# A change to a kernel

A Trainium2 kernel in raw Bass. Each change is traced through the code before it is run; then its result is given, and at the end why.

## The inputs

From the reference program:

~~~python
D_MODEL = 1024
BATCH = 1
SEQ = 256
DEPTH = 1
GLA_HEADS = 4
GLA_DK = D_MODEL // 16
GLA_DV = D_MODEL // 8
GLA_LOWRANK = 16
GLA_TAU = 16.0
GLA_CHUNK = 64
MOBA_HEADS = 4
MOBA_DH = 128
MOBA_BLOCK = 256
MOBA_TOPK = 3
MOBA_QCHUNK = 32
NUM_BUCKETS = 32
MAX_DISTANCE = 128
MAX_EXACT = NUM_BUCKETS // 2
D_FF = 2816
FFN_RES = 0.5
EPS = 1e-6
N_MOD = 9
GLA_QK_W = GLA_HEADS * GLA_DK
GLA_V_W = GLA_HEADS * GLA_DV
MOBA_W = MOBA_HEADS * MOBA_DH
IN_SIZES = (GLA_QK_W, GLA_QK_W, GLA_V_W, GLA_LOWRANK, GLA_V_W, MOBA_W, MOBA_W, MOBA_W, D_MODEL, D_MODEL)
IN_WIDTH = sum(IN_SIZES)
DEPTH_2 = 2
HEAD_DIM = 64
CONV_CH = 256
CONV_WIDTH = 3
HGRN_HEADS = 4
HGRN_DK = 64
HGRN_DV = 64
HGRN_QK = HGRN_HEADS * HGRN_DK
HGRN_WIDTH = HGRN_HEADS * HGRN_DV
CHUNK = 64
FOX_HEADS = 8
FOX_WIDTH = FOX_HEADS * HEAD_DIM
Q_BLOCK = 128
MIX_WIDTH = CONV_CH + HGRN_WIDTH + FOX_WIDTH
MIX_IN = sum(MIX_IN_SIZES)
MASK_VALUE = -1e30
_drawn_inputs = setup_inputs
def setup_inputs(seed=0):
    out = dict(first_inputs(seed))
    for name, value in second_inputs(seed + 1).items():
        if name != "x":
            out[name + "_2"] = value
    return out
def setup_inputs(seed=0):
    import zlib
    import numpy as np
    out = dict(_drawn_inputs(seed))
    spreads = {}
    factors = {'b_ada': 4.005,
     'norm_ff1': 4.383,
     'norm_mix': 2.799,
     'b_gla_lr': 5.848,
     'gla_norm': 6.442,
     'norm_ff2': 4.536,
     'ffn1_norm_2': 3.597,
     'hgrn_out_gain_2': 8.0,
     'fox_q_gain_2': 8.0,
     'fox_k_gain_2': 8.0,
     'ffn2_norm_2': 5.39}
    for name, (base, spread) in spreads.items():
        noise = np.random.default_rng([zlib.crc32(name.encode()), seed]).standard_normal(out[name].shape)
        drawn = base * np.exp(spread * noise) if base else spread * noise
        out[name] = __import__('jax').numpy.asarray(drawn.astype(out[name].dtype))
    for name, factor in factors.items():
        out[name] = (out[name] * factor).astype(out[name].dtype)
    return out
~~~

## The kernel

This version passes the check below. Parts that the changes do not touch are left out, as marked.

~~~python
from contextlib import ExitStack
import concourse.bass as bass
from concourse import mybir
import numpy as np
F32 = mybir.dt.float32
F32R = mybir.dt.float32r
U8 = mybir.dt.uint8
ALU = mybir.AluOpType
ACT = mybir.ActivationFunctionType
AX_X = mybir.AxisListType.X
P = 128
T = 256
TT = T // P
# ... lines 14 to 20 left out
LO_LEAD = 2
# ... lines 22 to 31 left out
LIN_FIRST = [3, 2, 2]
TAU = 16.0
GLA_CHUNKS = [("lq", 0, "f"), ("lk", 256, "f"), ("lv0", 512, "t"), ("lv1", 768, "t"),
# ... lines 35 to 44 left out
ATT_DH = [128, 64, 64]
ATT_FIRST = [10, 7, 7]
LIN_DV = [128, 64, 64]
Q_AT, K_AT = 4, 6
LIN_AT = [0, 2, 2]
def chunk_columns():
    cols, first = [], {}
    def add(name, counts):
        first[name] = len(cols)
        cols.extend(counts)
    def ffn(i):
        add(f"up{i}", [SLOT] * KF)
        add(f"down{i}", [KF // 2 * P] * (2 * KD))
    ffn(0)
    add("in0", [SLOT] * len(GLA_CHUNKS))
    add("branch", [KD * P] * KD)
    add("out0", [SLOT] * 4)
    ffn(1)
    for layer in (1, 2):
        ffn(2 * layer)
        add(f"in{layer}", [SLOT] * len(MIX_CHUNKS))
        add(f"out{layer}", [SLOT] * 4)
        ffn(2 * layer + 1)
    return cols, first
def att_slot(m, s, side):
    if m == 0:
        return s - ATT_FIRST[m] if side else None
    return 2 * (s - ATT_FIRST[m]) + side
# ... lines 73 to 90 left out
C_N = 512
# ... lines 92 to 115 left out
def build(nc, a, out):
    with ExitStack() as ctx:
        ctx.enter_context(nc.allow_non_contiguous_dma(reason="two vectors of a few elements"))
        def sb(name, shape, dt=F32):
            return ctx.enter_context(nc.sbuf_tensor(name, shape, dt))
        def sem(name):
            return ctx.enter_context(nc.semaphore(name))
        raw = sb("raw", [P, RING, SLOT])
        early = ExitStack()
        ada_early = early.enter_context(nc.sbuf_tensor("ada_early", [P, KD, 2 * D], F32))
        early.close()
        whi = sb("whi", [P, RING, SLOT], F32R)
        wlo = sb("wlo", [P, RING, SLOT], F32R)
        h = sb("h", [P, KD, T])
        u = sb("u", [P, KD, T])
        uhi = sb("uhi", [P, KD, T], F32R)
        ulo = sb("ulo", [P, KD, T], F32R)
        work = sb("work", [P, 4, T])
# ... lines 134 to 140 stand in the diff
        place_of_in_turn.close()
        in_turn = sb("in_turn", [P, 2 * PIECE])
        ada_raw = in_turn[:].rearrange("p (a c) -> p a c", a=2)
        qz = in_turn[:].rearrange("p (a t) -> p a t", t=T)
        const = sb("const", [P, C_N])
        ones = sb("ones", [P, P])
        vec_a = sb("vec_a", [P, P])
        vec_b = sb("vec_b", [P, P])
        c_act = sb("c_act", [P, KD])
        mod = sb("mod", [P, ADA])
        gain = sb("gain", [P, 3, KD])
        half = sb("half", [P, 2 * KD])
        eps = sb("eps", [P, 1])
        zero8 = sb("zero8", [P, KD])
        half8 = sb("half8", [P, KD])
        sumsq = sb("sumsq", [P, T])
        place_of_sq = ExitStack()
        negc_parts = place_of_sq.enter_context(nc.sbuf_tensor("negc_parts", [P, T], F32R))
        place_of_sq.close()
        sq = sb("sq", [P, T])
        stage = sq[:].rearrange("p (a c) -> p a c", a=2)
        rstd = sb("rstd", [P, T + TT])
        gain_f = sb("gain_f", [P, KD])
        wlr = sb("wlr", [P, KD, GLR_N])
        wff = sb("wff", [P, 2, KD, FF_N])
# ... lines 166 to 172 stand in the diff
        lb = sb("lb", [P, 8])
        lbt = sb("lbt", [P, 12])
        st_max = sb("st_max", [P, 2, 8])
        scratch = nc.dram_tensor("bias_by_distance", [4, 384], F32)
        intra = sb("intra", [P, 8, P])
        level_mask = sb("level_mask", [P, len(LEVELS) - 1, P], U8)
        toe = sb("toe", [P, 4, T])
        toe_row = toe[0:4, 0:2].rearrange("p a t -> p (a t)")[:, 0:384]
        rstd_f, sumsq_f, sq_f = toe[:, 0], toe[:, 1], toe[:, 2]
        qk_sq = toe
        hidden = ExitStack()
        hhi = hidden.enter_context(nc.sbuf_tensor("hhi", [P, KF, T], F32R))
        hlo = hidden.enter_context(nc.sbuf_tensor("hlo", [P, KF, T], F32R))
        hidden.close()
        lv = sb("lv", [P, TT, 512])
        place_of_aq_ak = ExitStack()
        mix_hi = place_of_aq_ak.enter_context(nc.sbuf_tensor("mix_hi", [P, KD, T], F32R))
        place_of_aq_ak.close()
        aq = sb("aq", [P, 4, T])
        ak = sb("ak", [P, 4, T])
        av = sb("av", [P, TT, 512])
        gat = sb("gat", [P, 20, T])
        lq, lk = gat[:, 16:18], gat[:, 18:20]
        mask_in = gat[:].rearrange("p a t -> p (a t)")[:, 0:(len(LEVELS) - 1) * P]
        early_sum = gat[:, 4:12].rearrange("p a t -> p (a t)")
        piece_sums = [intra[:].rearrange("p a c -> p (a c)")] * 5 + [gat[:, 12:16].rearrange("p a t -> p (a t)")] * 2
        bcum = sb("bcum", [P, 2, T])
        xqk = sb("xqk", [P, 2, 2, T])
# ... lines 201 to 206 stand in the diff
        ps_turn = ctx.enter_context(nc.psum_tensor("ps_turn", [P, 512], F32))
        acc = psum[0:2]
        ps_stat, ps_mod = psum[2], psum[3]
        ident = const[:, C_IDENT:C_IDENT + P]
        anti = const[:, C_ANTI:C_ANTI + P]
        same_head = const[:, C_HEAD:C_HEAD + P]
        causal = const[:, C_CAUSAL:C_CAUSAL + P]
        def pick(hd):
            return pick_parts[:, hd:hd + 1].to_broadcast([64, P])
        landed = [sem(f"landed{i}") for i in range(RING)]
        hi_ready = sem("hi_ready")
        lo_ready = sem("lo_ready")
        chunk_used = sem("chunk_used")
        evacuated = sem("evacuated")
        silu_ready = sem("silu_ready")
        hid_ready = sem("hid_ready")
# ... lines 223 to 238 left out
        vec_ready = sem("vec_ready")
        c_ready = sem("c_ready")
        x_turned = sem("x_turned")
        x_taken = sem("x_taken")
        mods = sem("mods")
        summed = sem("summed")
        stat = sem("stat")
        rms = sem("rms")
        scaled = sem("scaled")
        u_ready = sem("u_ready")
        uhi_ready = sem("uhi_ready")
        ulo_ready = sem("ulo_ready")
        mixed = sem("mixed")
        pe_glr, dve_glr, pe_z = sem("pe_glr"), sem("dve_glr"), sem("pe_z")
        z_ready = sem("z_ready")
        bcum_ready = sem("bcum_ready")
# ... lines 255 to 260 stand in the diff
        xqk_ready, level_ready, level_taken = sem("xqk_ready"), sem("level_ready"), sem("level_taken")
        lin_ready, lin_taken = sem("lin_ready"), sem("lin_taken")
        lin_sq, lin_stat, lin_rms = sem("lin_sq"), sem("lin_stat"), sem("lin_rms")
        gate_sig = sem("gate_sig")
        f_ready, f_taken, f_log, negc_ready = sem("f_ready"), sem("f_taken"), sem("f_log"), sem("negc_ready")
        scores_ready, max_ready, exp_ready = sem("scores_ready"), sem("max_ready"), sem("exp_ready")
        prob_ready, prob_turned, prob_t_ready = sem("prob_ready"), sem("prob_turned"), sem("prob_t_ready")
        att_ready, att_taken = sem("att_ready"), sem("att_taken")
        toe_psum, toe_sb, toe_out, toe_in = sem("toe_psum"), sem("toe_sb"), sem("toe_out"), sem("toe_in")
        qk_squared, qk_summed, qk_root, qk_normed = sem("qk_squared"), sem("qk_summed"), sem("qk_root"), sem("qk_normed")
        lb_in, lb_exp = sem("lb_in"), sem("lb_exp")
        out_turned, out_taken, stored = sem("out_turned"), sem("out_taken"), sem("stored")
        dve_done, act_done, pool_done = sem("dve_done"), sem("act_done"), sem("pool_done")
        A_C, A_FF1, A_MIX, A_FF2, A_FIN, A_ADA = 0, 8, 16, 24, 32, 40
        A_GLAN, A_BGL, A_HG, A_FQ, A_FK = 112, 113, 115, 117, 119
        B_FF1, B_MIX, B_FF2, B_LB, B_CONV = 0, 16, 32, 48, 52
        A_ROWS, B_ROWS = 121, 64
# ... lines 278 to 293 left out
        later_loads = [
# ... lines 295 to 299 left out
            (fbias[:], a["fox_f_bias_2"].rearrange("l h -> h l")),
        ]
        later_loads += [(prob[0:NUM_BUCKETS, :], a["by_distance"][0:NUM_BUCKETS]),
                        (prob_t[0:4, :], a["by_distance"][NUM_BUCKETS:])]
# ... lines 304 to 334 left out
        def score_bank(m, t):
            return ps_mod if m and t % 2 else ps_score
# ... lines 337 to 363 left out
        def _(sp):
# ... lines 365 to 432 left out
            for tt in range(TT):
                sp.wait_ge(out_taken, 2 * (tt + 1))
                sp.dma_start(out[0, tt * P:(tt + 1) * P], u[:].rearrange("p k t -> p (k t)")[:, tt * D:(tt + 1) * D]
# ... lines 436 to 438 left out
        def _(pool):
# ... lines 440 to 448 left out
            def square_tile(k, first, last):
# ... lines 450 to 453 left out
                ins = nc.gpsimd.tensor_tensor(sumsq[:], sumsq[:], sq[:], ALU.add)
# ... lines 455 to 470 left out
            def final_squares(k):
# ... lines 472 to 475 left out
                if k:
                    link(nc.gpsimd.tensor_tensor(sumsq_f, sumsq_f, sq[:], ALU.add))
# ... lines 478 to 480 left out
            def level_diffs(m, l):
                s = LEVELS[l]
                bl, br = halves(bcum[:], s)
                dl, dr = halves(dec[:, l % 2], s)
                if l == 0:
                    pool.wait_ge(bcum_ready, m + 1)
                elif l >= 2:
                    pool.wait_ge(xqk_ready, m * (len(LEVELS) - 1) + l - 1)
                if s == P:
                    nc.gpsimd.tensor_copy(dr, br)
                    last = bl[:, :, s - 1:s].to_broadcast([P, 2, s])
                    ins = nc.gpsimd.tensor_tensor(dl, last, bl, ALU.subtract)
                else:
                    last = bl[:, :, s - 1:s].to_broadcast([P, 2 * T // (2 * s), s])
                    nc.gpsimd.tensor_tensor(dr, br, last, ALU.subtract)
                    ins = nc.gpsimd.tensor_tensor(dl, last, bl, ALU.subtract)
                ins.then_inc(diffs, 1)
            def level_scale(m, l):
                s = LEVELS[l]
# ... lines 500 to 505 stand in the diff
                nc.gpsimd.tensor_tensor(xr, halves(lq, s)[1], dr, ALU.mult).then_inc(xqk_ready, 1)
            def conv(m):
                x_, c_, b_, y, tmp = gat[:, 4:6], gat[:, 6:8], gat[:, 12:14], u[:, 0:2], gat[:, 10:12]
                pool.wait_ge(evacuated, 2 + UNIT[f"in{m}"] + [name for name, _, _ in MIX_CHUNKS].index("g12") + 1)
                link(nc.gpsimd.tensor_tensor(x_, x_, c_, ALU.mult))
                def tap(w, hp):
                    at = B_CONV + 6 * (m - 1) + 2 * w + hp
                    return vec_b[:, at:at + 1]
                for hp in range(2):
                    link(nc.gpsimd.tensor_scalar(y[:, hp], x_[:, hp], tap(2, hp), 1.0, ALU.mult, ALU.mult))
                for w, back in ((1, 1), (0, 2)):
                    for hp in range(2):
                        link(nc.gpsimd.tensor_scalar(tmp[:, hp], x_[:, hp], tap(w, hp), 1.0, ALU.mult, ALU.mult))
                    link(nc.gpsimd.tensor_tensor(y[:, :, back:T], y[:, :, back:T], tmp[:, :, 0:T - back], ALU.add))
                nc.gpsimd.tensor_tensor(y, y, b_, ALU.mult).then_inc(conv_ready, 1)
            def mixer(m):
                if m:
                    nc.gpsimd.memset(in_turn[:], 0.0).then_inc(qz_clear, 1)
                for s in range(STEPS[m]):
# ... lines 525 to 530 left out
                    l = s - LIN_FIRST[m]
# ... lines 532 to 537 left out
            def affine(name, dst):
                g, b = norm_gain(name)
                i = STATS.index(name)
                for kk in range(4):
                    pool.wait_ge(scaled, 4 * i + kk + 1)
                    for k in (2 * kk, 2 * kk + 1):
                        ins = nc.gpsimd.tensor_scalar(dst[:, k], dst[:, k], g[:, k:k + 1], b[:, k:k + 1],
                                                      ALU.mult, ALU.add)
                    ins.then_inc(u_ready, 1)
            pool.dma_start(const[:], a["shape_constants"]).then_inc(consts, 16)
# ... lines 548 to 576 left out
        def _(act):
# ... lines 578 to 583 left out
            def split_ahead(n, it=0):
                if n + HI_LEAD < len(COLS):
                    split_hi(n + HI_LEAD, it)
# ... lines 587 to 590 left out
            def root_of_mean(name):
# ... lines 592 to 594 left out
                nc.scalar.activation(rstd[:, 0:w], ps_stat[:, 0:w], ACT.Sqrt, bias=eps[:], scale=1.0 / D).then_inc(rms, 1)
# ... lines 596 to 598 left out
            def gained_hi(g, e, k, it=0, per=0, per_e=0):
                act.wait_ge(evacuated, it * per_e + 2 + e + 1)
                nc.scalar.activation(tiles_of(uhi, k, it, per), tiles_of(h, k, it, per), ACT.Identity,
                                     scale=column(g, k, it, per)).then_inc(uhi_ready, 1)
            def final_norms():
                act.wait_ge(stat_f, 1)
                act.wait_ge(mean_f, 1)
                nc.scalar.activation(rstd[:, 0:T], sumsq_f, ACT.Sqrt, scale=1.0 / D).then_inc(rms_f, 1)
                nc.scalar.activation(rstd_f, ps_stat[:, 0:T], ACT.Sqrt, bias=eps[:], scale=1.0 / D).then_inc(rms_f, 1)
            def ffn(i):
                n0, e0 = seg(f"up{i}")
                def step(t, it=0):
                    dst = tiles_of(hhi, t, it, RING)
                    if i < 2:
                        act.wait_ge(chunk_used, it * RING + RING + n0 + t + 1)
                        nc.scalar.activation(silu[:, t % 2], acc[(e0 + t) % 2][:, 0:T], ACT.Silu).then_inc(silu_ready, 1)
                        split_ahead(n0 + t, it)
                        act.wait_ge(evacuated, it * RING + 2 + e0 + t + 1)
                        nc.scalar.copy(dst, hid[:, t % 2]).then_inc(hhi_ready, 1)
                    else:
# ... lines 619 to 621 left out
                        split_ahead(n0 + t, it)
# ... lines 623 to 627 left out
                def down(t, it=0):
                    split_ahead(n0 + t, it)
# ... lines 630 to 636 left out
            def att_exp(m, t):
# ... lines 638 to 643 left out
                for j, (lo, hi) in enumerate(((0, P), (P, 3 * P))):
                    nc.scalar.activation(prob[:, lo:hi], score_bank(m, t)[:, lo:hi], ACT.Exp,
                                         bias=st_max[:, t % 2, 2 + j:3 + j],
                                         accum_out=st_max[:, t % 2, 4 + j:5 + j]).then_inc(exp_ready, 1)
            def lin_root(m, xs, w):
                act.wait_ge(lin_stat, m + 1)
                link(nc.scalar.activation(xs, wide[:, 0:w * T].rearrange("p (k t) -> p k t", t=T), ACT.Ln, bias=eps[:],
                                          scale=1.0 / LIN_DV[m]))
                nc.scalar.activation(xs, xs, ACT.Exp, scale=-0.5).then_inc(lin_rms, 1)
# ... lines 653 to 661 left out
            def mixer(m):
# ... lines 663 to 667 left out
                xs = xqk[:].rearrange("p a b t -> p (a b) t")[:, 0:w]
                ds = dec.rearrange("p a b t -> p (a b) t")[:, 0:w]
                for s in range(steps):
                    if s == LIN_FIRST[m] - 1:
                        if m == 0:
                            act.wait_ge(z_ready, 1)
                        else:
                            act.wait_ge(evacuated, 2 + e0 + 1)
                        link(nc.scalar.activation(t_, z, ACT.Abs))
                        link(nc.scalar.activation(t_, t_, ACT.Exp, scale=-1.0))
                        if m:
                            link(nc.scalar.activation(gat[:, 12:14], z, ACT.Exp, scale=-1.0))
                        nc.scalar.activation(l_, t_, ACT.Ln, bias=1.0).then_inc(l_ready, 1)
                        if m:
                            for hp in range(2):
                                j = 2 * (m - 1) + hp
                                ins = nc.scalar.activation(gat[:, 14 + hp], gat[:, 12 + hp], ACT.Ln, bias=1.0,
# ... lines 685 to 693 stand in the diff
                    if m and s in (Q_AT + 1, K_AT + 1):
                        c = 2 * (m - 1) + (s == K_AT + 1)
                        for half_, ps in enumerate((ps_turn, ps_score)):
                            act.wait_ge(qk_summed, 2 * c + half_ + 1)
                            link(nc.scalar.activation(qk_sq[:, 2 * half_:2 * half_ + 2],
                                                      ps[:].rearrange("p (a t) -> p a t", a=2), ACT.Ln, bias=eps[:],
                                                      scale=1.0 / ATT_DH[m]))
                        nc.scalar.activation(qk_sq[:], qk_sq[:], ACT.Exp, scale=-0.5).then_inc(qk_root, 1)
                    l = s - LIN_FIRST[m]
                    if 0 <= l < len(LEVELS) - 1:
                        c = m * (len(LEVELS) - 1) + l + 1
                        act.wait_ge(diffs, c)
                        nc.scalar.activation(dec[:, l % 2], dec[:, l % 2], ACT.Exp,
                                             scale=1.0 / TAU if m == 0 else 1.0).then_inc(decays, 1)
                    for side in range(2):
                        att_exp(m, att_slot(m, s, side))
                        if side == 0 and s == LIN_OUT[m] + (m == 0):
# ... lines 711 to 714 left out
                    split_ahead(n0 + s)
# ... lines 716 to 729 left out
                if m == 0:
                    n0 = FIRST["branch"]
                    for t in range(KD):
                        split_ahead(n0 + t)
# ... lines 734 to 736 left out
                for t in range(4):
                    split_ahead(n0 + t)
# ... lines 739 to 748 left out
            nc.scalar.activation(lbt[:, 4:8], lbt[:, 0:4], ACT.Exp).then_inc(lb_exp, 1)
# ... lines 750 to 776 left out
        def _(dve):
            link = Chain(dve, dve_done)
            def split_lo(n, it=0):
                cols = COLS[n]
                dve.wait_ge(hi_ready, it * RING + n + 1)
                nc.vector.tensor_tensor(wlo[:, n % RING, 0:cols], raw[:, n % RING, 0:cols],
                                        whi[:, n % RING, 0:cols].bitcast(F32), ALU.subtract).then_inc(lo_ready, 1)
            def split_lo_half(n, side):
                if n >= len(COLS):
                    return
                c = slice(side * COLS[n] // 2, (side + 1) * COLS[n] // 2)
                dve.wait_ge(hi_ready, n + 1)
                ins = nc.vector.tensor_tensor(wlo[:, n % RING, c], raw[:, n % RING, c], whi[:, n % RING, c].bitcast(F32),
                                              ALU.subtract)
                if side:
                    ins.then_inc(lo_ready, 1)
            def split_ahead(n, it=0):
                if n + LO_LEAD < len(COLS):
                    split_lo(n + LO_LEAD, it)
            def split_u(name):
                q = SPLITS.index(name)
                for kk in range(4):
                    s = slice(2 * kk, 2 * kk + 2)
                    dve.wait_ge(uhi_ready, KD * q + 2 * kk + 2)
                    nc.vector.tensor_tensor(ulo[:, s], u[:, s], uhi[:, s].bitcast(F32), ALU.subtract
                                            ).then_inc(ulo_ready, 2)
            def gained_lo(q, g, k, it=0, per=0):
                dve.wait_ge(uhi_ready, it * per + KD * q + k + 1)
                nc.vector.scalar_tensor_tensor(out=tiles_of(ulo, k, it, per), in0=tiles_of(h, k, it, per),
                                               scalar=column(g, k, it, per),
                                               in1=tiles_of(uhi, k, it, per).bitcast(F32),
                                               op0=ALU.mult, op1=ALU.subtract).then_inc(ulo_ready, 1)
            def scale_u(name):
                dve.wait_ge(rms, STATS.index(name) + 1)
                link(nc.vector.reciprocal(rstd[:, 0:T], rstd[:, 0:T]))
# ... lines 812 to 817 left out
            def by_token(n):
                return rstd[:, 0:T].unsqueeze(1).to_broadcast([P, n, T])
            def scale_of(name):
                dve.wait_ge(rms, STATS.index(name) + 1)
                link(nc.vector.reciprocal(rstd[:], rstd[:]))
            def final_norms():
                dve.wait_ge(stat_f, 1)
                link(nc.vector.tensor_scalar(sq_f, ps_stat[:, 0:T], EPS, EPS * EPS * D, ALU.mult, ALU.add))
                nc.vector.tensor_tensor(sumsq_f, ps_stat[:, T:2 * T], sq_f, ALU.add).then_inc(mean_f, 1)
                dve.wait_ge(rms_f, 1)
                link(nc.vector.reciprocal(rstd[:, 0:T], rstd[:, 0:T]))
# ... lines 829 to 835 left out
            def early_sum_step(k, half_=None):
# ... lines 837 to 840 left out
                else:
                    dve.wait_ge(early_step, k - DIRECT)
                    ins = nc.vector.scalar_tensor_tensor(out=early_sum[:, c], in0=ada_early[:, k, c],
                                                         scalar=c_act[:, k:k + 1], in1=early_sum[:, c],
                                                         op0=ALU.mult, op1=ALU.add)
                ins.then_inc(early_step, 1)
            def ada_sum(j, it=0):
# ... lines 848 to 854 left out
                else:
                    dve.wait_ge(ada_step, it * RING + j)
                    ins = nc.vector.scalar_tensor_tensor(out=dst, in0=w, scalar=c_act[:, k:k + 1], in1=dst,
                                                         op0=ALU.mult, op1=ALU.add)
                ins.then_inc(ada_step, 1)
            def group_take(g, it=0):
                lo = (2 + g) * KD
                if isinstance(it, int):
                    dst, bias = mod[:, lo:lo + KD], vec_a[:, A_ADA + lo:A_ADA + lo + KD]
                else:
                    dst = mod[:, bass.ds(it * RING + lo, KD)]
                    bias = vec_a[:, bass.ds(it * RING + A_ADA + lo, KD)]
                dve.wait_ge(mod_ready, it + 2 * (g + 3))
                nc.vector.tensor_tensor(dst, ps_mod[:, 0:KD], bias, ALU.add).then_inc(mod_taken, 1)
            def gain_make(j, at):
                link(nc.vector.tensor_scalar(gain[:, j], mod[:, (3 * j + 1) * KD:(3 * j + 2) * KD], 1.0, None, ALU.add))
                nc.vector.tensor_tensor(gain[:, j], gain[:, j], vec_a[:, at:at + 8], ALU.mult).then_inc(mods, 1)
            def ffn(i):
                n0, e0 = seg(f"up{i}")
                def step(t, it=0):
                    g = it * RING + KF * i + t + 1
                    ps = acc[(e0 + t) % 2]
                    if i < 2:
# ... lines 878 to 880 left out
                        split_ahead(n0 + t, it)
                        if i == 0:
                            ada_sum(2 + t, it)
                    else:
# ... lines 885 to 888 left out
                        split_ahead(n0 + t, it)
# ... lines 890 to 893 left out
                    nc.vector.tensor_tensor(tiles_of(hlo, t, it, RING), src, tiles_of(hhi, t, it, RING).bitcast(F32),
                                            ALU.subtract).then_inc(hlo_ready, 1)
# ... lines 896 to 904 left out
                def down(t, it=0):
                    if t % 2 == 0:
                        split_ahead(n0 + t, it)
                        if i == 0:
                            ada_sum(2 + KF + t, it)
                    else:
# ... lines 911 to 913 left out
                        nc.vector.scalar_tensor_tensor(out=hm, in0=acc[(e0 + m) % 2][:, 0:T], scalar=gm, in1=hm,
                                                       op0=ALU.mult, op1=ALU.add).then_inc(evacuated, 1)
                        if after is not None:
                            gained_lo(SPLITS.index(FOLLOWS[f"down{i}"]), after, m, it, 2)
                        split_ahead(n0 + t, it)
                        if i == 0:
                            ada_sum(2 + KF + t, it)
                turns = 2 * KD // RING - 1 if i else 0
                if turns:
                    with dve.Fori(0, turns) as it:
                        for t in range(RING):
                            down(t, it)
                for t in range(turns * RING, 2 * KD):
                    down(t)
            def log_gates(m):
                z, l_, la, t_ = gat[:, 8:10], gat[:, 6:8], gat[:, 10:12], gat[:, 4:6]
                dve.wait_ge(l_ready, [1, 3, 5][m])
                link(nc.vector.tensor_scalar(la, z, 0.0, None, ALU.min))
                link(nc.vector.tensor_tensor(la, la, l_, ALU.subtract))
                if m:
                    link(nc.vector.tensor_tensor(la, la, gat[:, 14:16], ALU.add))
                    link(nc.vector.tensor_scalar(t_, z, 0.0, None, ALU.max))
                    nc.vector.tensor_tensor(t_, t_, l_, ALU.add).then_inc(kexp_in, 1)
# ... lines 937 to 959 stand in the diff
                    dve.wait_ge(intra_clear, 1)
                if l == 0:
                    ins = nc.vector.tensor_copy(cross[:], wide[:].rearrange("p (a b c) -> p a b c", b=2, c=P)[:, :, 0])
                else:
                    ins = nc.vector.copy_predicated(intra[:], level_mask[:, l - 1].unsqueeze(1).to_broadcast([P, 8, P]),
                                                    wide[:].rearrange("p (a c) -> p a c", c=P))
                ins.then_inc(level_taken, 1)
            def softmax(m, t):
                c = sum(ATT_HEADS[:m]) + t
                st = st_max[:, t % 2]
                ps = score_bank(m, t)
                dve.wait_ge(scores_ready, c + 1)
                nc.vector.reduce_max(st[:, 0:1], ps[:, 0:P], AX_X)
                link(nc.vector.reduce_max(st[:, 1:2], ps[:, P:3 * P], AX_X))
                nc.vector.tensor_scalar(st[:, 2:4], st[:, 0:2], -1.0, None, ALU.mult).then_inc(max_ready, 1)
                dve.wait_ge(exp_ready, 2 * c + 2)
                link(nc.vector.reciprocal(st[:, 6:8], st[:, 4:6]))
# ... lines 977 to 979 left out
            def prob_take(m, t):
                c = sum(ATT_HEADS[:m]) + t
                dve.wait_ge(prob_turned, c + 1)
                nc.vector.tensor_copy(prob_t[:], ps_turn[:, 0:3 * P]).then_inc(prob_t_ready, 1)
# ... lines 984 to 1009 left out
            def take(m, s):
# ... lines 1011 to 1017 left out
                elif name == "lk":
                    dst = lk
# ... lines 1020 to 1033 left out
                else:
                    for tt in range(TT):
                        ins = v.tensor_scalar(dst[:, tt], ps[:, tt], rstd[:, T + tt:T + tt + 1], None, ALU.mult)
# ... lines 1037 to 1054 left out
            def split_mixed_lo(m, pairs):
                q = SPLITS.index("branch" if m == 0 else f"out{m}")
                for kk in pairs:
                    c = slice(2 * kk, 2 * kk + 2)
                    dve.wait_ge(uhi_ready, KD * q + 2 * PAIRS[m].index(kk) + 2)
                    nc.vector.tensor_tensor(mix_lo[:, c], u[:, c], mix_hi[:, c].bitcast(F32), ALU.subtract
                                            ).then_inc(ulo_ready, 2)
            def mixer(m):
                n0, e0 = seg(f"in{m}")
                w = LIN_DV[m] * 4 // P
                lin = u[:, LIN_AT[m]:LIN_AT[m] + w]
                xs = xqk[:].rearrange("p a b t -> p (a b) t")[:, 0:w]
                ds = dec.rearrange("p a b t -> p (a b) t")[:, 0:w]
                for s in range(STEPS[m]):
                    if m == 0 and s < KD:
                        ada_sum(5 * KD + 2 * s)
                        ada_sum(5 * KD + 2 * s + 1)
                    if m == 0 and s == 0:
                        dve.wait_ge(pe_glr, 1)
# ... lines 1074 to 1081 stand in the diff
                        for hp in range(2):
                            ins = nc.vector.tensor_scalar(gat[:, 8 + hp], wide[:, hp * T:(hp + 1) * T],
# ... lines 1084 to 1090 stand in the diff
                        qk_square(m, aq if s == Q_AT else ak)
                    if m and s in (Q_AT + 1, K_AT + 1):
# ... lines 1093 to 1099 stand in the diff
                            nc.vector.tensor_copy(lin, wide[:, 0:w * T].rearrange("p (k t) -> p k t", t=T)
                                                  ).then_inc(lin_taken, 1)
                    take(m, s)
                    l = s - LIN_FIRST[m] - 1
                    if 0 <= l < len(LEVELS):
# ... lines 1105 to 1112 stand in the diff
                        split_mixed_lo(m, range(4))
                if m:
                    split_mixed_lo(m, PAIRS[m][2:3])
                    lin_gate(m, lin, xs, ds)
                    split_mixed_lo(m, PAIRS[m][3:])
                if m == 0:
                    n0, e0 = seg("branch")
                    dve.wait_ge(gate_sig, 2)
                    for t in range(KD):
                        split_ahead(n0 + t)
                        ps = acc[(e0 + t) % 2]
                        dve.wait_ge(chunk_used, RING + n0 + t + 1)
                        nc.vector.tensor_tensor(u[:, t], ps[:, 0:T], gat[:, 4 + t], ALU.mult)
                        ins = nc.vector.tensor_tensor(silu[:, t % 2], ps[:, T:2 * T], gat[:, 12 + t], ALU.mult)
                        ins.then_inc(evacuated, 1)
                        dve.wait_ge(evacuated, 2 + e0 + t + 1)
                        ins = nc.vector.tensor_tensor(u[:, t], u[:, t], silu[:, t % 2], ALU.add)
# ... lines 1130 to 1138 left out
                for t in range(4):
                    split_ahead(n0 + t)
                    dve.wait_ge(chunk_used, RING + n0 + t + 1)
                    ps = acc[(e0 + t) % 2]
                    if m == 0:
                        for j in range(2):
                            g = mod[:, 5 * KD + 2 * t + j:5 * KD + 2 * t + j + 1]
                            ins = nc.vector.scalar_tensor_tensor(out=h[:, 2 * t + j], in0=ps[:, j * T:(j + 1) * T],
                                                                 scalar=g, in1=h[:, 2 * t + j],
                                                                 op0=ALU.mult, op1=ALU.add)
                    else:
                        ins = nc.vector.tensor_tensor(h[:, 2 * t:2 * t + 2], ps[:].rearrange("p (a t) -> p a t", a=2),
                                                      h[:, 2 * t:2 * t + 2], ALU.add)
# ... lines 1152 to 1160 left out
            nc.vector.tensor_tensor(pick_parts[:], const[0:64, C_IDENT:C_IDENT + 8], const[0:64, C_IDENT + 32:C_IDENT + 40],
                                    ALU.add)
# ... lines 1163 to 1165 left out
            nc.vector.tensor_copy(vec_a[:, 0:A_ROWS], ps_score[:, 0:A_ROWS])
            ins = nc.vector.tensor_copy(vec_b[:, 0:B_ROWS], ps_score[:, P:P + B_ROWS])
# ... lines 1168 to 1176 left out
            link(nc.vector.tensor_tensor(lbt[:, 0:2], l0, lbt[:, 8:10], ALU.subtract))
            nc.vector.tensor_tensor(lbt[:, 2:4], l1, lbt[:, 8:10], ALU.subtract).then_inc(lb_in, 1)
            dve.wait_ge(lb_exp, 1)
            link(nc.vector.tensor_tensor(lbt[:, 8:10], lbt[:, 4:6], lbt[:, 6:8], ALU.add))
# ... lines 1181 to 1183 left out
            link(nc.vector.tensor_tensor(lb[:, 0:2], lbt[:, 0:2], lbt[:, 0:2], ALU.subtract))
            link(nc.vector.tensor_tensor(lb[:, 2:4], lbt[:, 0:2], lbt[:, 2:4], ALU.add))
            link(nc.vector.tensor_tensor(lb[:, 2:4], lb[:, 2:4], lbt[:, 0:2], ALU.subtract))
            link(nc.vector.tensor_scalar(lb[:, 0:4], lb[:, 0:4], 0.0, 1.0, ALU.max, ALU.min))
            link(nc.vector.tensor_scalar(lb[:, 4:8], lb[:, 0:4], -1.0, 1.0, ALU.mult, ALU.add))
# ... lines 1189 to 1199 left out
            link(nc.vector.tensor_tensor(mod[:, 0:2 * KD], ps_mod[:, 0:2 * KD], vec_a[:, A_ADA:A_ADA + 2 * KD], ALU.add))
# ... lines 1201 to 1208 left out
            nc.vector.tensor_tensor(toe_row, ps_turn[0:4, 0:384], prob_t[0:4, :], ALU.add
# ... lines 1210 to 1237 left out
        def _(pe):
# ... lines 1239 to 1257 left out
            def token_tiles(n, dst, tiles):
                vh, vl = kview(whi, n % RING, KD, 256), kview(wlo, n % RING, KD, 256)
                for tt in tiles:
                    c = slice(tt * P, (tt + 1) * P)
                    for k in range(KD):
                        d = dst[:, tt * 256:(tt + 1) * 256]
# ... lines 1264 to 1280 left out
            def norm(name):
# ... lines 1282 to 1284 left out
                if i > 2:
                    for tt in range(TT):
                        ins = mm(ps_stat[:, T + tt:T + tt + 1], sumsq[:, tt * P:(tt + 1) * P], ones[:, 0:1],
# ... lines 1288 to 1293 left out
            def ffn(i, stats=None):
# ... lines 1295 to 1306 left out
                with pe.Fori(0, 2 * KD // RING, wide_) as it:
                    for t in range(wide_ * RING):
                        if i == 0 and t == 1:
                            group_sum(2, it)
                        m, side = t // 2, t % 2
                        chunk_in(n0 + t, it)
                        if side == 0:
                            bank_free(e0 + m, it, 2)
                        if t < 2:
                            pe.wait_ge(hlo_ready, KF * i + KF // 2 * (side + 1))
                        vh = kview(whi, (n0 + t) % RING, KF // 2, P)
                        vl = kview(wlo, (n0 + t) % RING, KF // 2, P)
                        for k in range(KF // 2):
                            kk = side * (KF // 2) + k
# ... lines 1321 to 1323 left out
            def level_column(hd, tt):
                return (4 * (hd % 2) + 2 * (hd // 2) + tt) * P
            def level_scores(m, l):
# ... lines 1327 to 1332 left out
                for hd in range(4):
                    r, hp = slice(64 * (hd % 2), 64 * (hd % 2) + 64), hd // 2
                    key = xqk[:, l % 2] if s else lk
                    query = xqk[:, l % 2] if s else lq
                    if l == 0:
                        j = level_column(hd, 0)
                        ins = mm(wide[:, j:j + P], key[r, hp, 0:P], query[r, hp, P:T], start=True, stop=True)
                    else:
                        for tt in range(TT):
                            c = slice(tt * P, (tt + 1) * P)
                            j = level_column(hd, tt)
                            ins = mm(wide[:, j:j + P], key[r, hp, c], query[r, hp, c], start=True, stop=True)
                ins.then_inc(level_ready, 1)
            def lin_out(m):
                dv = LIN_DV[m]
                pe.wait_ge(level_taken, (m + 1) * len(LEVELS))
                for hd in range(4):
                    vals = [lv[:, tt, hd * dv:(hd + 1) * dv] for tt in range(TT)]
# ... lines 1351 to 1356 left out
                    mm(dst[:, P:T], vals[0], cross[:, j // 2], start=True, stop=False)
# ... lines 1358 to 1367 left out
            def att_scores(m, t):
# ... lines 1369 to 1378 left out
                if m and t == 0:
                    pe.wait_ge(qk_normed, m)
                    pe.wait_ge(negc_ready, m)
                for dst, qs, n in ((ps[:, 0:P], slice(0, P), P), (ps[:, P:3 * P], slice(P, T), T)):
# ... lines 1383 to 1385 left out
                    else:
                        mm(dst, pick(t), negc_parts[0:64, 0:n], start=False, stop=False)
# ... lines 1388 to 1397 left out
            def att_out(m, t):
# ... lines 1399 to 1403 left out
                vals = [av[:, tt, t * dh:(t + 1) * dh] for tt in range(TT)]
                r = slice(0, P) if m == 0 else slice(64 * (t % 2), 64 * (t % 2) + 64)
                dst = ps_stat[r, T:2 * T]
                mm(dst[:, 0:P], vals[0], prob_t[:, 0:P], start=True, stop=True)
                mm(dst[:, P:T], vals[0], prob_t[:, P:2 * P], start=True, stop=False)
                mm(dst[:, P:T], vals[1], prob_t[:, 2 * P:3 * P], start=False, stop=True).then_inc(att_ready, 1)
# ... lines 1410 to 1418 left out
            def qk_stat(m, j):
                c = 2 * (m - 1) + j
                for half_, ps in enumerate((ps_turn, ps_score)):
# ... lines 1422 to 1424 left out
            def mixer(m):
                n0, e0 = seg(f"in{m}")
                waits = KD * SPLITS.index(f"in{m}")
                if m:
                    pe.wait_ge(evacuated, e0 + 2)
                    pe.wait_ge(wff_ready, 2)
                    for k in range(KD):
                        ins = mm(ps_score[0:FF_N, 0:T], wff[:, m - 1, k], h[:, k], start=k == 0, stop=k == KD - 1)
                    ins.then_inc(f_ready, 1)
                    norm(f"in{m}")
                for s in range(STEPS[m]):
# ... lines 1436 to 1440 left out
                    for side in range(2):
                        if IN_CHUNKS[m][s][2] == "t":
                            ins = token_tiles(n0 + s, dst, [side])
                        else:
                            ins = feature_tiles(n0 + s, dst, [side], 256, KD, waits if s == 0 else None)
                        if side:
                            ins.then_inc(chunk_used, 1)
                        att_phase(m, att_slot(m, s, side))
                        if m and side == 0 and s == LIN_OUT[m]:
                            lin_out(m)
                    if m == 0 and s == 0:
# ... lines 1452 to 1455 left out
                        for hp in range(2):
                            ins = mm(wide[:, hp * T:(hp + 1) * T], wgl[:, hp * P:(hp + 1) * P], glr,
# ... lines 1458 to 1461 left out
                    l = s - LIN_FIRST[m] - 1
# ... lines 1463 to 1509 left out
            nc.tensor.transpose(ps_score[:, 0:A_ROWS], stage[0:A_ROWS, 0], const[0:A_ROWS, C_IDENT:C_IDENT + A_ROWS])
            nc.tensor.transpose(ps_score[:, P:P + B_ROWS], stage[0:B_ROWS, 1],
                                const[0:B_ROWS, C_IDENT:C_IDENT + B_ROWS]).then_inc(turned_a, 1)
            pe.wait_ge(x_in, 16)
            xt = u[:].rearrange("p k t -> p (k t)")
            for k in range(KD):
                if k >= 2:
                    pe.wait_ge(x_taken, k - 1)
                for tt in range(TT):
                    at = k % 2 * 512 + tt * P
                    ins = nc.tensor.transpose(wide[:, at:at + P],
                                              xt[:, tt * D + k * P:tt * D + (k + 1) * P], ident)
# ... lines 1522 to 1547 left out
            for c in range(TT * KD // 4):
                tt, k0 = c // 2, 4 * (c % 2)
                if c >= 2:
                    pe.wait_ge(out_taken, c - 1)
                for k in range(4):
                    at = c % 2 * 512 + k * P
                    ins = nc.tensor.transpose(wide[:, at:at + P], h[:, k0 + k, tt * P:(tt + 1) * P], ident)
# ... lines 1555 to 1575 left out
~~~

## The check

Each version is built for the chip and then run in the instruction-level simulator with its race detector on. The run must end, and the outputs must be finite and agree with the reference within bounds. A version can fail by a data race, a semaphore race, a deadlock, NaN or inf, wrong values, a read of memory that it has not written, or a refusal by the build. The simulator fills memory that was never written with NaN and refuses most reads of bytes that still belong to an earlier tile.

## Change 1, to the kernel above

~~~diff
--- before.py
+++ after.py
@@ -134,7 +134,6 @@
         silu, hid = work[:, 0:2], work[:, 2:4]
         gate_up = work[:].rearrange("p (a b) t -> p a b t", a=2)
         dec = work[:].rearrange("p (a b) t -> p a b t", a=2)
-        f8 = work[0:8]
         glr = work[0:GLR_N, 2]
         place_of_in_turn = ExitStack()
         mix_lo = place_of_in_turn.enter_context(nc.sbuf_tensor("mix_lo", [P, KD, T], F32R))
@@ -166,7 +165,6 @@
         wgl = sb("wgl", [GLR_N, 256])
         rel = sb("rel", [NUM_BUCKETS, 4])
         fbias = sb("fbias", [8, 2])
-        negc = f8[:, 1]
         pick_parts = sb("pick_parts", [64, 8], F32R)
         ident_r = sb("ident_r", [P, P], F32R)
         causal_r = sb("causal_r", [P, P], F32R)
@@ -201,6 +199,8 @@
         cross = sb("cross", [P, 4, P])
         prob = sb("prob", [P, 384])
         prob_t = sb("prob_t", [P, 384])
+        f_gate, f_log1p = [cross[0:8, 2 * i:2 * i + 2].rearrange("p a c -> p (a c)") for i in range(2)]
+        negc = prob_t[0:8, 0:T]
         psum = [ctx.enter_context(nc.psum_tensor(f"bank{i}", [P, 512], F32)) for i in range(4)]
         wide = ctx.enter_context(nc.psum_tensor("wide", [P, 1024], F32))
         ps_score = ctx.enter_context(nc.psum_tensor("ps_score", [P, 512], F32))
@@ -255,6 +255,7 @@
         conv_ready, qz_clear = sem("conv_ready"), sem("qz_clear")
         lin_mixed = sem("lin_mixed")
         stat_f, rms_f, mean_f = sem("stat_f"), sem("rms_f"), sem("mean_f")
+        lk_ready = sem("lk_ready")
         l_ready = sem("l_ready")
         kexp_in, kexp_out = sem("kexp_in"), sem("kexp_out")
         diffs, decays = sem("diffs"), sem("decays")
@@ -500,6 +501,8 @@
                 dl, dr = halves(dec[:, l % 2], s)
                 xl, xr = halves(xqk[:, l % 2], s)
                 pool.wait_ge(decays, m * (len(LEVELS) - 1) + l + 1)
+                if m and l == 0:
+                    pool.wait_ge(lk_ready, 2 * m)
                 if l >= 2:
                     pool.wait_ge(level_ready, m * len(LEVELS) + l - 1)
                 nc.gpsimd.tensor_tensor(xl, halves(lk, s)[0], dl, ALU.mult)
@@ -685,9 +688,9 @@
                                                            scale=lb[:, j:j + 1])
                             ins.then_inc(l_ready, 1)
                             act.wait_ge(f_taken, m)
-                            link(nc.scalar.activation(f8[:, 1], f8[:, 0], ACT.Abs))
-                            link(nc.scalar.activation(f8[:, 1], f8[:, 1], ACT.Exp, scale=-1.0))
-                            nc.scalar.activation(f8[:, 2], f8[:, 1], ACT.Ln, bias=1.0).then_inc(f_log, 1)
+                            link(nc.scalar.activation(negc, f_gate, ACT.Abs))
+                            link(nc.scalar.activation(negc, negc, ACT.Exp, scale=-1.0))
+                            nc.scalar.activation(f_log1p, negc, ACT.Ln, bias=1.0).then_inc(f_log, 1)
                     if m and s == LIN_FIRST[m]:
                         act.wait_ge(kexp_in, m)
                         nc.scalar.activation(lk, t_, ACT.Exp, scale=-1.0).then_inc(kexp_out, 1)
@@ -937,23 +940,22 @@
                 for hp in range(2):
                     for tt in range(TT):
                         v = la[:, hp, tt * P:(tt + 1) * P]
-                        link(nc.vector.tensor_tensor_scan(bcum[:, hp, tt * P:(tt + 1) * P], v, v, 0.0,
-                                                          ALU.add, ALU.bypass))
-                if m:
-                    dve.wait_ge(kexp_out, m)
-                    for hp in range(2):
-                        j = 2 * (m - 1) + hp
-                        link(nc.vector.tensor_scalar(lk[:, hp], lk[:, hp], lb[:, 4 + j:5 + j], None, ALU.mult))
-                    dve.wait_ge(f_log, m)
-                    link(nc.vector.tensor_scalar(f8[:, 0], f8[:, 0], 0.0, None, ALU.min))
-                    link(nc.vector.tensor_tensor(f8[:, 0], f8[:, 2], f8[:, 0], ALU.subtract))
-                    link(nc.vector.tensor_tensor_scan(negc, f8[:, 0], f8[:, 0], 0.0, ALU.add, ALU.bypass))
-                    link(nc.vector.tensor_scalar(negc_parts[0:64], const[0:64, 0:T], 0.0, None, ALU.mult))
-                    link(nc.vector.tensor_copy(negc_parts[0:8], negc))
-                    nc.vector.tensor_tensor(negc_parts[32:40], negc, negc_parts[0:8].bitcast(F32), ALU.subtract
-                                            ).then_inc(negc_ready, 1)
-                    dve.wait_ge(negc_ready, m)
-                nc.vector.tensor_copy(st_max[:, 0, 0:1], bcum[:, 0, 0:1]).then_inc(bcum_ready, 1)
+                        ins = nc.vector.tensor_tensor_scan(bcum[:, hp, tt * P:(tt + 1) * P], v, v, 0.0, ALU.add, ALU.bypass)
+                ins.then_inc(bcum_ready, 1)
+            def keys_and_forget_gates(m):
+                dve.wait_ge(kexp_out, m)
+                for hp in range(2):
+                    j = 2 * (m - 1) + hp
+                    nc.vector.tensor_scalar(lk[:, hp], lk[:, hp], lb[:, 4 + j:5 + j], None, ALU.mult
+                                            ).then_inc(lk_ready, 1)
+                dve.wait_ge(f_log, m)
+                link(nc.vector.tensor_scalar(f_gate, f_gate, 0.0, None, ALU.min))
+                link(nc.vector.tensor_tensor(f_gate, f_log1p, f_gate, ALU.subtract))
+                nc.vector.tensor_scalar(negc_parts[0:64], const[0:64, 0:T], 0.0, None, ALU.mult)
+                link(nc.vector.tensor_tensor_scan(negc, f_gate, f_gate, 0.0, ALU.add, ALU.bypass))
+                link(nc.vector.tensor_copy(negc_parts[0:8], negc))
+                nc.vector.tensor_tensor(negc_parts[32:40], negc, negc_parts[0:8].bitcast(F32), ALU.subtract
+                                        ).then_inc(negc_ready, 1)
             def level_take(m, l):
                 dve.wait_ge(level_ready, m * len(LEVELS) + l + 1)
                 if m == 0 and l == 1:
@@ -1074,8 +1076,8 @@
                         nc.vector.tensor_copy(glr, ps_stat[0:GLR_N, T:2 * T]).then_inc(dve_glr, 1)
                     if m and s == 0:
                         dve.wait_ge(f_ready, m)
-                        link(nc.vector.tensor_tensor(f8[:, 0], ps_score[0:8, 0:T], rstd[0:8, 0:T], ALU.mult))
-                        nc.vector.tensor_scalar(f8[:, 0], f8[:, 0], fbias[:, m - 1:m], None, ALU.add
+                        link(nc.vector.tensor_tensor(f_gate, ps_score[0:8, 0:T], rstd[0:8, 0:T], ALU.mult))
+                        nc.vector.tensor_scalar(f_gate, f_gate, fbias[:, m - 1:m], None, ALU.add
                                                 ).then_inc(f_taken, 1)
                     if m == 0 and s == 1:
                         dve.wait_ge(pe_z, 1)
@@ -1084,7 +1086,6 @@
                                                           vec_a[:, A_BGL + hp:A_BGL + hp + 1], None, ALU.add)
                         ins.then_inc(z_ready, 1)
                     if s == LIN_FIRST[m]:
-                        split_ahead(n0 + s)
                         log_gates(m)
                     if m and s in (Q_AT, K_AT):
                         dve.wait_ge(evacuated, 2 + e0 + s)
@@ -1093,7 +1094,7 @@
                         qk_norm(m, s == K_AT + 1)
                     for side in range(2):
                         att_phase(m, att_slot(m, s, side))
-                        if side == 0 and s != LIN_FIRST[m]:
+                        if side == 0:
                             split_lo_half(n0 + s + LO_LEAD, 0)
                         if side == 0 and s == LIN_OUT[m] + (m == 0):
                             dve.wait_ge(lin_ready, m + 1)
@@ -1105,8 +1106,9 @@
                         level_take(m, l)
                     if m and s == STEPS[m] - 1:
                         split_mixed_lo(m, PAIRS[m][:2])
-                    if s != LIN_FIRST[m]:
-                        split_lo_half(n0 + s + LO_LEAD, 1)
+                    split_lo_half(n0 + s + LO_LEAD, 1)
+                    if m and s == LIN_FIRST[m]:
+                        keys_and_forget_gates(m)
                     if m == 0 and s == LIN_OUT[m] + 2:
                         lin_gate(m, lin, xs, ds)
                     if m == 0 and s == STEPS[m] - 2:
~~~

### Trace

1. The hunks, in the diff's order.
   - `f8 = work[0:8]` and `negc = f8[:, 1]` go.
   - `f_gate` and `f_log1p` become `cross[0:8, 0:2]` and `cross[0:8, 2:4]`, each flattened to [8, 256]. `negc` becomes `prob_t[0:8, 0:256]`.
   - A new semaphore `lk_ready` appears.
   - Pool `level_scale` waits `lk_ready >= 2*m` at `m and l == 0`.
   - The ScalarE Abs/Exp/Ln chain uses the new names.
   - `log_gates` loses its links on the scans, its `m` block and the `st_max` dummy copy. The last scan now increments `bcum_ready`.
   - `keys_and_forget_gates` holds the removed work and runs after `take` and the second half split at `s == LIN_FIRST[m]`.
   - The `s == 0` gate hunk is renamed.
   - `split_ahead(n0 + s)` before `log_gates` becomes two `split_lo_half` calls.

2. Shapes and legality. `cross` is [128, 4, 128], so `cross[0:8, 0:2]` flattens to 256 contiguous elements, equal to T. `prob_t` has 384 columns, so 0:256 fits. Both start at partition 0 in SBUF, as `fbias[:, m - 1:m]` and `ps_score[0:8, 0:T]` do in their own memories. No SBUF grows.

3. Could `f_gate` be written while PE still reads `cross` from the previous mixer? `lin_out(m-1)` reads `cross[:, j // 2]`. VectorE writes `f_gate` at `s == 0` after `dve.wait_ge(f_ready, m)`. `f_ready` is incremented by PE matmuls that PE issues after the whole of mixer m-1. The Trainium skill's TensorE page states that matmuls start and complete in program order, so those reads are over. Closed by `f_ready`.

4. Does anything overwrite `cross` before the gates are consumed? The only printed writer is `level_take(m, 0)`, at s = LIN_FIRST + 1 = 3 for m = 1, 2. `keys_and_forget_gates` ends at s = 2. ScalarE's reads of `f_gate` and its write of `f_log1p` are closed by `dve.wait_ge(f_log, m)`. The scan reading `f_gate` is linked. Closed.

5. `negc` in `prob_t`: the previous readers are PE's `att_out(m-1, t)` and, at the start, `toe_row`'s VectorE read. ScalarE writes `negc` after `f_taken >= m`, which follows `f_ready >= m`, which follows every `att_out(m-1)`. The startup read precedes all mixers on VectorE. The next writer is `prob_take(m, 0)`, whose slot is `2 * (s - 7) + side`, so it falls at s around 7 or later, far behind s = 2 and behind semaphore waits. Initialisation: ScalarE's Abs writes all [8, 256], then Exp, then Ln to `f_log1p`; `f_log` then lets VectorE in, and the scan overwrites `negc` before it is copied. Closed.

6. `work` and `dec`: formerly row 1 of `work` held `negc`, so Pool's writes to `dec[:, 0]` had to follow the scan, and `bcum_ready` came last for that. With `negc` gone from `work`, Pool may write `dec` straight after `bcum_ready`. No gate name points into `work` any more.

7. The unlinked scans. For hp 0, 1 and tt 0, 1 the four scans read disjoint parts of `la` and write disjoint parts of `bcum`. `la` was finished by linked operations. Does an increment on the fourth cover the first three? The VectorE queue is strict FIFO, by the skill's PSUM page, and a next op starts after the pipe empties unless it is not held, by its VectorE page. The passing kernel increments `z_ready` and `level_ready`-style counts from the last of several in the same way. No later VectorE line in the printed block reads `bcum`. Pool waits `bcum_ready >= m + 1`: counts 1, 2, 3 for m = 0, 1, 2. Closed.

8. `lk_ready` counts: two increments per m in {1, 2}, giving 2 then 4. Pool waits 2 for m = 1 and 4 for m = 2, so both halves are required. For l >= 1 Pool is already past the wait. PE's read of `lk` itself (`key = ... if s else lk`) belongs to the zero level, after PE has consumed earlier `xqk` levels that Pool made behind this wait. The exact waits of `level_scores` are left out, but `xqk` of level 0 has to be awaited for its own read. For m = 0 `lk` comes from `take`, unchanged.

9. The `kexp_out` wait moved behind `take(m, 2)`. Could `take` overwrite `t_` = `gat[:, 4:6]` while ScalarE reads it for `lk`? The chunk list is left out. `dve.wait_ge(evacuated, 2 + e0 + s)` followed by `qk_square` of `aq` at s = 4 and of `ak` at s = 6, each four tiles wide and two tiles per chunk, puts chunks 2 and 3 into `aq` and 4 and 5 into `ak`. So `take(m, 2)` writes `aq`, not `gat`. Later takes follow `dve.wait_ge(kexp_out, m)`. For m = 0, chunk 3 is `lv1`, which goes to `lv`. Closed.

10. Inside the new function: `lk[:, 0]` and `lk[:, 1]` are disjoint and read after `kexp_out`. The zero write to `negc_parts[0:64]` carries no link, but a linked scan stands between it and the copy into rows 0:8, and in-order completion covers it. `softmax` uses the same form: an unlinked `reduce_max`, a linked one, then a read of both. The copy is linked before the subtraction into rows 32:40. PE waits `negc_ready >= m`, and one increment per m gives 1 and 2. The dropped VectorE wait on it guarded only the dummy copy.

11. Is there a cycle? At s = 2 ScalarE waits `kexp_in` (from `log_gates`), then `diffs`, which Pool gives after `bcum_ready`. Both come before VectorE's split. The old `split_ahead(n0 + 2)` needed `split_hi(n0 + 4)` before `log_gates`, while ScalarE stood at `kexp_in`, so `HI_LEAD` is at least 3 and the new later position is easier. VectorE's `take(m, 2)` needs PE's chunk n0 + 2, whose low part was made at s = 0. PE runs no level at s = 2, since l = -1. Then `lk_ready` comes, Pool scales level 0, PE runs it at s = 3, and VectorE takes it at s = 3. No cycle.

12. Split counts: at s = LIN_FIRST one `lo_ready` increment came from `split_ahead`; now it comes from side 1 of `split_lo_half`. The target `n0 + s + LO_LEAD` is the same chunk and the total is unchanged.

13. The forecast: the riskiest new access is ScalarE's kexp read of `gat[:, 4:6]` beside `take(m, 2)`, closed by the chunk placement that the `qk_square` waits imply. Next is Pool's read of `lk`, closed by `lk_ready >= 2 * m`. No fault follows from the printed lines, so a pass is expected.

Verdict before the run: it passes the check (chance of passing: 87 in 100).

### Result

The version passed the check.

## Why change 1 passed

A near version failed with a data race:

~~~text
RaceCondition: Single-core race (core 0)
WRITE(work) without proper synchronization with prior op READ(work) which is Activation instruction #369, but this WRITE is only synchronized with Activation instructions through #368.
Prior Instruction I-2753 : ACT Activation wait:S[f_taken]>=1 out=[dt.float32@work_set+256:[[1024, 8], [1, 256]]] in=[dt.float32@work_set:[[1024, 8], [1, 256]], 0, 1, 0] func=ActivationFunctionType.Abs  update:S[act_done]++1
Current Instruction I-1543 :  PL TensorCopy wait:S[bcum_ready]>=2 out=[dt.float32@work_set+128:[[1024, 128], [256, 2], [1, 128]]] in=[dt.float32@bcum_set+128:[[512, 128], [256, 2], [1, 128]]] 
~~~

From that version to this one:

~~~diff
--- before.py
+++ after.py
@@ -135,5 +135,4 @@
         gate_up = work[:].rearrange("p (a b) t -> p a b t", a=2)
         dec = work[:].rearrange("p (a b) t -> p a b t", a=2)
-        f8 = work[0:8]
         glr = work[0:GLR_N, 2]
         place_of_in_turn = ExitStack()
@@ -167,5 +166,4 @@
         rel = sb("rel", [NUM_BUCKETS, 4])
         fbias = sb("fbias", [8, 2])
-        negc = f8[:, 1]
         pick_parts = sb("pick_parts", [64, 8], F32R)
         ident_r = sb("ident_r", [P, P], F32R)
@@ -202,4 +200,6 @@
         prob = sb("prob", [P, 384])
         prob_t = sb("prob_t", [P, 384])
+        f_gate, f_log1p = [cross[0:8, 2 * i:2 * i + 2].rearrange("p a c -> p (a c)") for i in range(2)]
+        negc = prob_t[0:8, 0:T]
         psum = [ctx.enter_context(nc.psum_tensor(f"bank{i}", [P, 512], F32)) for i in range(4)]
         wide = ctx.enter_context(nc.psum_tensor("wide", [P, 1024], F32))
@@ -689,7 +689,7 @@
                             ins.then_inc(l_ready, 1)
                             act.wait_ge(f_taken, m)
-                            link(nc.scalar.activation(f8[:, 1], f8[:, 0], ACT.Abs))
-                            link(nc.scalar.activation(f8[:, 1], f8[:, 1], ACT.Exp, scale=-1.0))
-                            nc.scalar.activation(f8[:, 2], f8[:, 1], ACT.Ln, bias=1.0).then_inc(f_log, 1)
+                            link(nc.scalar.activation(negc, f_gate, ACT.Abs))
+                            link(nc.scalar.activation(negc, negc, ACT.Exp, scale=-1.0))
+                            nc.scalar.activation(f_log1p, negc, ACT.Ln, bias=1.0).then_inc(f_log, 1)
                     if m and s == LIN_FIRST[m]:
                         act.wait_ge(kexp_in, m)
@@ -950,8 +950,8 @@
                                             ).then_inc(lk_ready, 1)
                 dve.wait_ge(f_log, m)
-                link(nc.vector.tensor_scalar(f8[:, 0], f8[:, 0], 0.0, None, ALU.min))
-                link(nc.vector.tensor_tensor(f8[:, 0], f8[:, 2], f8[:, 0], ALU.subtract))
+                link(nc.vector.tensor_scalar(f_gate, f_gate, 0.0, None, ALU.min))
+                link(nc.vector.tensor_tensor(f_gate, f_log1p, f_gate, ALU.subtract))
                 nc.vector.tensor_scalar(negc_parts[0:64], const[0:64, 0:T], 0.0, None, ALU.mult)
-                link(nc.vector.tensor_tensor_scan(negc, f8[:, 0], f8[:, 0], 0.0, ALU.add, ALU.bypass))
+                link(nc.vector.tensor_tensor_scan(negc, f_gate, f_gate, 0.0, ALU.add, ALU.bypass))
                 link(nc.vector.tensor_copy(negc_parts[0:8], negc))
                 nc.vector.tensor_tensor(negc_parts[32:40], negc, negc_parts[0:8].bitcast(F32), ALU.subtract
@@ -1077,6 +1077,6 @@
                     if m and s == 0:
                         dve.wait_ge(f_ready, m)
-                        link(nc.vector.tensor_tensor(f8[:, 0], ps_score[0:8, 0:T], rstd[0:8, 0:T], ALU.mult))
-                        nc.vector.tensor_scalar(f8[:, 0], f8[:, 0], fbias[:, m - 1:m], None, ALU.add
+                        link(nc.vector.tensor_tensor(f_gate, ps_score[0:8, 0:T], rstd[0:8, 0:T], ALU.mult))
+                        nc.vector.tensor_scalar(f_gate, f_gate, fbias[:, m - 1:m], None, ALU.add
                                                 ).then_inc(f_taken, 1)
                     if m == 0 and s == 1:
~~~

The place most easily broken is the scratch for the forget gates. In the near version `f8 = work[0:8]` shares bytes with `dec`, which is also a view of `work`. `bcum_ready` is already released by the last scan there, before the gate work is done.

The message shows the pair. ScalarE's Abs reads `work_set` from offset 0 (`f8[:, 0]`), #369. Pool's `nc.gpsimd.tensor_copy(dr, br)` writes `work` from +128 in 256-wide rows, after only `wait:S[bcum_ready]>=2`. Columns 128 to 255 of row 0 on eight partitions overlap. Pool is ordered with Activation only through #368, likely the `l_ready` work that `log_gates` awaited.

Before the change, `dve.wait_ge(f_log, m)` stood ahead of the `bcum_ready` increment, so ScalarE's gate chain was over before Pool wrote.

This version moves the data away: `f_gate` and `f_log1p` lie in `cross`, `negc` in `prob_t`. Pool's printed level code writes neither. `cross` is next written by `level_take(m, 0)` at s = 3, behind `dve.wait_ge(f_log, m)` at s = 2. `prob_t` is next written by `prob_take`, from s = 7 or later. `f_ready` orders the new writes after PE's earlier reads. The deciding rule, from code and message: a semaphore covers only work ordered before its increment.

The trace in hindsight. Step 6 decided it, with steps 3 to 5 closing the new homes. Step 6 is loose in one point: "formerly row 1 of `work` held `negc`, so Pool's writes to `dec[:, 0]` had to follow the scan". `dec[:, 0]` is rows 0 and 1, and the gates used rows 0, 1 and 2; the near run failed on row 0, the Abs input, not on `negc`. The conclusion of step 6 stands. Step 10 says that the dropped `negc_ready` wait "guarded only the dummy copy"; that copy incremented `bcum_ready` after the gate work, and it was this increment, with or without the wait, that kept Pool's writes to `work` behind VectorE's last read of `negc`; here the increment could move ahead of the gate work because `negc` and the other gate rows left `work`. Step 7 cites the Trainium skill's VectorE page for the pipe emptying but leaves out its caveat that this is a start-to-start gap and not a data-visibility fence; the page alone does not show that the fourth scan's increment covers the first three. The counts 2 and 4 for `lk_ready` and 1, 2, 3 for `bcum_ready` recount correctly. Steps 8, 9 and 11 rested partly on left-out lines (`level_scores` waits, the chunk list, `HI_LEAD`); the pass settles these doubts for the simulator, while the chip was not run.

To carry over. When a release semaphore is moved ahead of work it used to follow, list every buffer that work reads or writes, overlapping views included, and check for each that the released engine does not touch it or is ordered behind that work in another way (here `lk_ready` for `lk`), and that any new homes have their own ordering.
